# A change to a kernel

A Trainium2 kernel in Tile. Each change is traced through the code before it is run; then its result is given, and at the end why.

## The inputs

From the reference program:

~~~python
D_MODEL = 2048
BATCH = 1
SEQ = 512
DEPTH = 1
HEAD_DIM = 64
MIX_WIDTH = D_MODEL
SWA_WIDTH = 3 * MIX_WIDTH // 8
SWA_HEADS = SWA_WIDTH // HEAD_DIM
SWA_KV_HEADS = SWA_HEADS // 3
SWA_GROUP = SWA_HEADS // SWA_KV_HEADS
WINDOW = 128
SWA_BLOCK = 128
REL_BUCKETS = 32
REL_MAX_DIST = 128
GLA_WIDTH = 3 * MIX_WIDTH // 8
GLA_HEADS = 4
GLA_DV = GLA_WIDTH // GLA_HEADS
GLA_DK = GLA_DV // 2
GLA_LOWRANK = 16
GLA_CHUNK = 64
GATE_NORMALIZER = 16.0
GATE_LOG_MIN = -1.0
SB_WIDTH = MIX_WIDTH - SWA_WIDTH - GLA_WIDTH
SB_HEADS = SB_WIDTH // HEAD_DIM
SB_BLOCK = 128
D_FF = 4 * D_MODEL
RMS_EPS = 1e-6
NEG_INF = -1e30
PROJ_SIZES = (
    SWA_WIDTH, SWA_KV_HEADS * HEAD_DIM, SWA_KV_HEADS * HEAD_DIM,
    GLA_HEADS * GLA_DK, GLA_HEADS * GLA_DK, GLA_WIDTH, GLA_WIDTH, GLA_LOWRANK,
    SB_WIDTH, SB_WIDTH, SB_WIDTH,
)
PROJ_WIDTH = sum(PROJ_SIZES)
kernel_name = 'hybrid_swa_gla_stickbreak_block'
_drawn_inputs = setup_inputs
def setup_inputs(seed: int = 0) -> dict:
    key = jax.random.key(seed)
    ks = jax.random.split(key, 15)
    f32 = jnp.float32
    def nrm(k, shape, scale):
        return jax.random.normal(k, shape, f32) * scale
    def gain(k, shape):
        return 1.0 + 0.05 * jax.random.normal(k, shape, f32)
    return {
        'x': nrm(ks[0], (BATCH, SEQ, D_MODEL), 1.0),
        'norm_mix': gain(ks[1], (DEPTH, D_MODEL)),
        'w_in': nrm(ks[2], (DEPTH, D_MODEL, PROJ_WIDTH), D_MODEL ** -0.5),
        'swa_sinks': nrm(ks[3], (DEPTH, SWA_HEADS), 0.5),
        'rel_bias': nrm(ks[4], (REL_BUCKETS, SWA_HEADS), 0.5),
        'gla_gate_w': nrm(ks[5], (DEPTH, GLA_LOWRANK, GLA_HEADS * GLA_DK), GLA_LOWRANK ** -0.5),
        'gla_gate_b': nrm(ks[6], (DEPTH, GLA_HEADS * GLA_DK), 0.1),
        'gla_norm': gain(ks[7], (DEPTH, GLA_DV)),
        'swa_out_norm': gain(ks[8], (DEPTH, SWA_WIDTH)),
        'sb_out_norm': gain(ks[9], (DEPTH, SB_WIDTH)),
        'w_out': nrm(ks[10], (DEPTH, MIX_WIDTH, D_MODEL), MIX_WIDTH ** -0.5),
        'norm_mlp': gain(ks[11], (DEPTH, D_MODEL)),
        'w_mlp_in': nrm(ks[12], (DEPTH, D_MODEL, D_FF), D_MODEL ** -0.5),
        'w_mlp_out': nrm(ks[13], (DEPTH, D_FF, D_MODEL), D_FF ** -0.5),
        'norm_final': gain(ks[14], (D_MODEL,)),
    }
def setup_inputs(seed=0):
    import zlib
    import numpy as np
    out = dict(_drawn_inputs(seed))
    spreads = {}
    factors = {'swa_sinks': 5.782,
     'gla_gate_b': 4.081,
     'gla_norm': 10.212,
     'sb_out_norm': 7.697,
     'swa_out_norm': 4.263,
     'norm_mlp': 2.99}
    for name, (base, spread) in spreads.items():
        noise = np.random.default_rng([zlib.crc32(name.encode()), seed]).standard_normal(out[name].shape)
        drawn = base * np.exp(spread * noise) if base else spread * noise
        out[name] = __import__('jax').numpy.asarray(drawn.astype(out[name].dtype))
    for name, factor in factors.items():
        out[name] = (out[name] * factor).astype(out[name].dtype)
    return out
~~~

## The kernel

This version passes the check below. Parts that the changes do not touch are left out, as marked.

~~~python
import math
from contextlib import ExitStack, nullcontext
import numpy as np
import concourse.bass as bass
import concourse.tile as tile
from concourse import mybir
from concourse._compat import with_exitstack
F32 = mybir.dt.float32
F32R = mybir.dt.float32r
BF16 = mybir.dt.bfloat16
I32 = mybir.dt.int32
AF = mybir.ActivationFunctionType
ALU = mybir.AluOpType
AX = mybir.AxisListType
P = 128
SEQ = 512
NT = SEQ // P
DM = 2048
DFF = 8192
HD = 64
SWA_H = 12
SWA_KV = 4
GLA_H = 4
DK = 96
DV = 192
# ... lines 26 to 36 left out
    same = (i[:, None] // 64) == (i[None, :] // 64)
# ... lines 38 to 51 left out
    oh[32] = np.where(inside, f(0), f(NEG))
    return c, oh
@with_exitstack
def trunk(ctx, tc, x, norm_mix, w_in, sinks, rel_bias, gate_w, gate_b, gla_norm,
# ... lines 56 to 64 stand in the diff
    tp4 = ctx.enter_context(tc.tile_pool(name="tp4", bufs=4))
    sm = ctx.enter_context(tc.tile_pool(name="sm", bufs=4))
    dp = ctx.enter_context(tc.tile_pool(name="dp", bufs=1, space=bass.MemoryType.DRAM))
    pg = ctx.enter_context(tc.tile_pool(name="pg", bufs=4, space=bass.MemoryType.PSUM))
    pz = ctx.enter_context(tc.tile_pool(name="pz", bufs=4, space=bass.MemoryType.PSUM))
    def bcast(src, n, parts=P):
        return src.rearrange("(o n) -> o n", o=1).broadcast_to([parts, n])
    ident = cst.tile([P, P], F32, name="ident")
# ... lines 73 to 75 left out
    def rsqrt_mean(ss, n, width):
        v = sm.tile([P, n], F32, tag=f"v{n}", name="v")
        V.tensor_scalar(out=v, in0=ss, scalar1=1.0 / width, scalar2=EPS, op0=ALU.mult, op1=ALU.add)
        r = sm.tile([P, n], F32, tag=f"r{n}", name="r")
        G.tensor_tensor(out=r, in0=v, in1=mhalf[:, :n], op=ALU.pow)
        return r
    def split_psum(ps_ap, hi_ap, lo_ap):
        S.activation(hi_ap, ps_ap, AF.Copy)
        V.tensor_tensor(out=lo_ap, in0=ps_ap, in1=hi_ap.bitcast(F32), op=ALU.subtract)
# ... lines 85 to 87 left out
            raw = wp.tile([P, 4, 512], F32, tag="raw", name="raw", bufs=2)
# ... lines 89 to 95 left out
                hi = wp.tile([P, 2, 512], F32R, tag="whi", name="whi", bufs=3)
# ... lines 97 to 103 left out
        T.matmul(ps, lhsT=sh, rhs=mh, start=first, stop=False)
        T.matmul(ps, lhsT=sh, rhs=ml, start=False, stop=False)
        T.matmul(ps, lhsT=sl, rhs=mh, start=False, stop=last)
# ... lines 107 to 114 left out
                    banks.append(pg.tile([P, 512], F32, tag="acc", name="acc"))
# ... lines 116 to 129 left out
        for _ in gemm_steps(*args):
            pass
    fillers = {}
    def fill(n):
        while n > 0 and fillers:
            name = next(iter(fillers))
            n -= 1
            if next(fillers[name], True):
                del fillers[name]
    def finish(*names):
        while any(n in fillers for n in names):
# ... lines 141 to 161 stand in the diff
    def qkh(name, shape=(P, 512), dt=F32):
        return own("qkh", 6, name, shape, dt)
    def stage(name):
        return own("stage", 3, name)
    def values(name):
        return own("v", 2, name, (P, NT, HD))
    def junk():
        return tp4.tile([P, 512], BF16, tag="junk", name="junk", bufs=2)
# ... lines 170 to 177 left out
    for q in range(4):
# ... lines 179 to 186 left out
        for a in range(4):
            tp = pz.tile([P, 512], F32, tag="z", name="tp")
# ... lines 189 to 192 left out
            V.scalar_tensor_tensor(out=hT[q][1][:, a], in0=tp, scalar=g, in1=hT[q][0][:, a].bitcast(F32),
                                   op0=ALU.mult, op1=ALU.subtract)
        for t in range(NT):
            S.activation(junk(), xs[t], AF.Square, accum_out=ssq[:, t, q : q + 1])
    ss4 = sm.tile([P, NT], F32, tag="ss4", name="ss4")
# ... lines 198 to 205 stand in the diff
        for t in range(NT):
            diag = sb("diag", (P, P))
            V.tensor_scalar_mul(diag, ident, rt[:, t : t + 1])
            T.matmul(rp_[:, t * P : (t + 1) * P], lhsT=ones, rhs=diag, start=True, stop=True)
        V.tensor_copy(R, rp_)
    dmix = {k: dp.tile([SEQ, w], F32, name=f"dmix{k}") for k, w in ((1536, 512), (0, 512), (512, 256), (768, 256), (1024, 512))}
# ... lines 212 to 218 left out
    def copy_out(dst, src):
        ev[0] += 1
        if ev[0] % 2:
            S.copy(dst, src)
        else:
            V.tensor_copy(dst, src)
    def ev_rows(dst):
        def f(j, ps):
            tl = stage("rows")
            scale_out(tl, ps, rt[:, j : j + 1])
            nc.sync.dma_start(dst(j), tl)
        return f
    def ev_cols(dst):
        def f(j, ps):
            tl = stage("cols")
            V.tensor_tensor(out=tl, in0=ps, in1=R, op=ALU.mult)
            nc.sync.dma_start(dst[j], tl)
        return f
    def pipeline(items, stages, rate, between={}, turn=None):
        state = [dict() for _ in items]
        owed = 0.0
        for step in range(len(items) + len(stages) - 1):
            if step in between:
                between[step]()
            for si in turn or range(len(stages) - 1, -1, -1):
                k = step - si
                if 0 <= k < len(items):
                    with tc.high_priority() if si < 2 else nullcontext():
                        stages[si](state[k], *items[k])
            owed += rate
            fill(int(owed))
            owed -= int(owed)
    QS = HD ** -0.5
    dcv = dp.tile([SEQ, 512], F32, name="dcv")
    dcq, dck = ([dp.tile([P, SEQ], F32, name=f"{n}{j}") for j in range(4)] for n in ("dcq", "dck"))
    def cv_ahead(gi):
# ... lines 255 to 280 stand in the diff
    nc.sync.dma_start(oh, honehot)
    bps = pz.tile([P, 512], F32, tag="z", name="bps")
    T.matmul(bps[:SWA_H, :384], lhsT=rb, rhs=oh, start=True, stop=True)
    bv_sb = sa("bv_sb", (SWA_H, 384))
    V.tensor_copy(bv_sb, bps[:SWA_H, :384])
# ... lines 286 to 290 left out
        raw = raw2("raw2")
# ... lines 292 to 296 left out
        S.activation(qh, raw, AF.Copy, scale=QS)
        hi = slice(HD, P)
        V.scalar_tensor_tensor(out=qh[hi], in0=raw[hi], scalar=QS, in1=qh[hi].bitcast(F32),
                               op0=ALU.mult, op1=ALU.subtract)
        return qh
    def split_k(raw):
        kh = qkh("kh", dt=F32R)
        kl = qkh("kl", (HD, 512), F32R)
        S.activation(kh, raw, AF.Copy)
        V.tensor_tensor(out=kl, in0=raw[:HD], in1=kh[:HD].bitcast(F32), op=ALU.subtract)
        return kh, kl
    def qk(z, qh, qs, k, ks, last=True):
# ... lines 309 to 319 stand in the diff
        S.activation(e, e, AF.Ln, bias=1.0)
# ... lines 321 to 340 stand in the diff
    daqk = [[dp.tile([P, SEQ], F32, name=f"daqk{half}{j}") for j in range(4)] for half in range(2)]
    def aqk_block(half):
        return gemm_steps(kgroups([(O_AK + 128 * half, O_AK + 128 * half + 128), (O_AQ + 384 * half, O_AQ + 384 * half + 384)]),
                          hT, "W", ev_cols(daqk[half]))
# ... lines 345 to 351 left out
        fillers[name] = block(name)
# ... lines 353 to 368 left out
        qh, k, _ = hd[h]
# ... lines 370 to 378 left out
        V.scalar_tensor_tensor(out=e[:, :n], in0=z[:, :n], scalar=0.0, in1=e[:, :n], op0=ALU.max, op1=ALU.add)
        c = st["c"] = sa("c")
        rev = slice(n - 1, None, -1)
        V.tensor_tensor_scan(out=c[:, rev], data0=e[:, rev], data1=e[:, rev],
                             initial=0.0, op0=ALU.add, op1=ALU.bypass)
        V.tensor_tensor(out=c[:, :n], in0=z[:, :n], in1=c[:, :n], op=ALU.subtract)
# ... lines 385 to 387 left out
        tp = pz.tile([P, 512], F32, tag="z", name="wtp")
# ... lines 389 to 406 left out
    pipeline([(h, i) for h in range(SB_H) for i in range(NT)],
             [sb_load, sb_split, sb_logits, sb_weights, sb_transpose, sb_values], RSB, {}, SBT)
# ... lines 409 to 416 left out
        V.scalar_tensor_tensor(out=o, in0=o, scalar=r[:, i : i + 1], in1=gsb, op0=ALU.mult, op1=ALU.mult)
# ... lines 418 to 420 left out
    lsp = sa("lsp", (P, 16, 2 * LR), F32R)
    S.activation(lsp[:, :, 0:LR], lraw, AF.Copy)
    V.tensor_tensor(out=lsp[:, :, LR:], in0=lraw, in1=lsp[:, :, 0:LR].bitcast(F32), op=ALU.subtract)
    lps = pz.tile([P, 512], F32, tag="z", name="lps")
    for k in range(16):
# ... lines 426 to 555 stand in the diff
        if ip:
            return
        g = h // 3
        blk = daqk[h // 6]
# ... lines 560 to 563 left out
        bias = own("bias", 2, "bias", (P, 256))
# ... lines 565 to 577 left out
        mx, nm, den = sw[h // 2]
        qh, bias = qb[h]
# ... lines 580 to 595 left out
        mx, nm, den = sw[h // 2]
# ... lines 597 to 602 left out
        tp = pz.tile([P, 512], F32, tag="z", name="ptp")
# ... lines 604 to 613 left out
    def sw_values(st, h, ip):
# ... lines 615 to 619 left out
        for u in range(2):
            i = 2 * ip + u
            c = i * P + hu * HD
            for j in range(2 if i else 1):
                s = u * 256 + j * P
                T.matmul(o[:, c : c + HD], lhsT=st["pT"][:, s : s + P], rhs=v[:, max(i - 1, 0) + j],
                         start=(hu == 0 and i == 0 and j == 0), stop=(hu == 1 and i == NT - 1 and j == 1),
                         skip_group_check=True)
        if hu == 0 or ip == 0:
            return
        mx, nm, den = sw[hq]
        es = sm.tile([P, NT, 2], F32, tag="es", name="es")
        pair = sinkb[:, h - 1 : h + 1].rearrange("p (o a) -> p o a", o=1).broadcast_to([P, NT, 2])
        V.tensor_tensor(out=es, in0=pair, in1=mx, op=ALU.subtract)
        S.activation(es, es, AF.Exp)
        V.tensor_tensor(out=es, in0=es, in1=den, op=ALU.add)
        V.reciprocal(es, es)
        for i in range(NT):
# ... lines 638 to 648 stand in the diff
    ss = sm.tile([P, NT, 2], F32, tag="ss8", name="ss8")
    for i in range(NT):
        for c in range(2):
            S.activation(junk()[:, :384], oa[i][:, c * 384 : (c + 1) * 384], AF.Square, accum_out=ss[:, i, c : c + 1])
    ssr = sm.tile([P, NT], F32, tag="ss4", name="ss4")
    V.reduce_sum(ssr, ss, axis=AX.X)
    r = rsqrt_mean(ssr, NT, 768)
    for i in range(NT):
        for c in range(2):
            o = oa[i][:, c * 384 : (c + 1) * 384]
# ... lines 659 to 669 stand in the diff
    nbank = [-1]
    def bank(name):
        if nbank[0] < 0:
            if name != "Y":
                return pg.tile([P, 512], F32, tag="acc", name=name)
# ... lines 675 to 679 left out
    def add(out_, a, b, eng=G):
        eng.tensor_tensor(out=out_, in0=a, in1=b, op=ALU.add)
    def sub(out_, a, b, eng=G):
        eng.tensor_tensor(out=out_, in0=a, in1=b, op=ALU.subtract)
    ORDER = ("A11", "S1", "S2", "A12", "S3", "S4", "A22")
    ORDER0 = ("A11", "A12", "S1", "S2", "S4", "S3", "A22")
    def t_operands(quad, order, ahead=True, before=None):
        b11, b12, b21, b22 = ([quad(i, j, h) for h in range(2)] for i in (1, 2) for j in (1, 2))
        shape = [P, b11[0].shape[1], b11[0].shape[2]]
# ... lines 689 to 691 left out
        t1 = []
        src = {"A11": b11, "S1": t1, "S2": b11, "A12": b21, "S3": b12, "S4": b22, "A22": b21}
        for p in order:
            if before:
                before(p)
            with tc.high_priority() if ahead else nullcontext():
                res = []
                for half in src[p]:
                    hi = wp.tile(shape, F32R, tag="whi", name="whi", bufs=3)
                    lo = wp.tile(shape, F32R, tag="wlo", name="wlo", bufs=3)
                    S.activation(hi, half, AF.Copy)
# ... lines 703 to 709 stand in the diff
                if p == max("S1", "A12", key=order.index):
                    diff(b21, b21, b11)
            yield p, res
    def raw_tiles(srcs):
# ... lines 714 to 716 left out
                raw = (wp, rp)[i // 2].tile([P, 4, 512], F32, tag="raw", name="raw", bufs=2)
# ... lines 718 to 720 left out
    def strassen(quad, sops, mm, nb, after, order=ORDER, before=None, by_rows=False, ahead=True):
        X = Y = Z = None
        for p, wt in t_operands(quad, order, ahead, before):
            if p == "A11":
                X = dst = [bank("X") for _ in range(nb)]
            elif p == "S1":
                Z = dst = [bank("Z") for _ in range(nb)]
            elif p == "A12":
                Y = dst = [bank("Y") for _ in range(nb)]
# ... lines 730 to 736 left out
    def row_group(acc, sops, wsrc, k1, k2, done=None, order=ORDER, rscale=None, before=None):
        for np_ in range(2):
            raws = raw_tiles([wsrc[k : k + 512, n * 1024 + np_ * 512 : n * 1024 + np_ * 512 + 512]
                              for k in (k1, k2) for n in range(2)])
            def quad(i, j, h):
                return raws[2 * (i - 1) + j - 1][:, 2 * h : 2 * h + 2]
            def mm(dst, s, wt, h, start, rows):
                (sh, sl, _), (wh, wl) = s, wt
                for u in rows:
                    us = slice(u * P, (u + 1) * P)
                    for k in range(2):
                        kc = 2 * h + k
                        T.matmul(dst[u], lhsT=sh[:, kc, us], rhs=wh[:, k], start=start and k == 0, stop=False, skip_group_check=True)
                        T.matmul(dst[u], lhsT=sh[:, kc, us], rhs=wl[:, k], start=False, stop=False, skip_group_check=True)
                        T.matmul(dst[u], lhsT=sl[:, kc, us], rhs=wh[:, k], start=False, stop=h == 1 and k == 1, skip_group_check=True)
            def after(p, X, Y, Z, rows):
                todo = {"A11": (X, 0, 0), "S1": (Z, 1, 1), "S2": (X, 0, 1), "A12": (Y, 0, 0),
                        "S3": (X, 1, 1), "S4": (Z, 0, 1), "A22": (X, 1, 0)}[p]
                bk, th, nh = todo
                for u in rows:
                    a = acc[2 * th + u][nh][:, np_ * 512 : np_ * 512 + 512]
                    if rscale:
                        V.scalar_tensor_tensor(out=a, in0=bk[u], scalar=rscale[2 * th + u], in1=a, op0=ALU.mult, op1=ALU.add)
                    else:
                        V.tensor_tensor(out=a, in0=bk[u], in1=a, op=ALU.add)
# ... lines 762 to 768 stand in the diff
    def will_free(*names_ops):
        places.extend(op[2] for op in names_ops)
    def split_bank(ps, hi, lo):
        S.activation(hi, ps, AF.Copy)
        V.tensor_tensor(out=lo, in0=ps, in1=hi.bitcast(F32), op=ALU.subtract)
    def nat_transpose(nat, op, u):
        ps = bank("tp")
        for k in range(4):
            T.transpose(out=ps[:, k * P : (k + 1) * P], in_=nat[:, k * P : (k + 1) * P], identity=ident)
        us = slice(u * P, (u + 1) * P)
# ... lines 779 to 811 stand in the diff
                src = dmix[k0 + c0]
# ... lines 813 to 839 stand in the diff
    up_ops = {}
    xsq = [sm.tile([P, 4], F32, tag="ssq4", name="xsq") for _ in range(NT)]
    AT = {"A11": (0, 0), "A12": (0, 1), "A21": (1, 0), "A22": (1, 1)}
    part = {}
    def chunks(name, h):
        th, nh = AT[name]
        for k2 in range(0, 4, 2):
            ps = bank("tp")
# ... lines 848 to 860 left out
        hi, lo, _ = up_op(name, h, pools)
        S.activation(hi, src, AF.Copy)
        V.tensor_tensor(out=lo, in0=src, in1=hi.bitcast(F32), op=ALU.subtract)
# ... lines 864 to 869 left out
    def plain_op(name, h, pool, *pools):
        f = temp(name, h, pool)
        for k, ps, g in chunks(name, h):
            S.activation(f[:, k], ps, AF.Copy, scale=g)
        sum_op(name, h, f, *pools)
    def a21(h, pool, *pools):
        t1, t3 = part["A22", h], temp("S3", h, pool)
        a = list(chunks("A21", h))
        for k, ps, g in a:
            V.scalar_tensor_tensor(out=t1[:, k], in0=ps, scalar=g, in1=t1[:, k], op0=ALU.mult, op1=ALU.add)
        sum_op("S1", h, t1, *pools)
        for k, ps, g in a:
            V.scalar_tensor_tensor(out=t3[:, k], in0=ps, scalar=g, in1=part["A11", h][:, k], op0=ALU.mult, op1=ALU.subtract)
# ... lines 883 to 890 left out
    def s3_op(h, *pools):
        t = part["S3", h]
        hi, lo, _ = up_op("S3", h, pools)
        S.activation(hi, t, AF.Copy, scale=-1.0)
        V.scalar_tensor_tensor(out=lo, in0=t, scalar=-1.0, in1=hi.bitcast(F32), op0=ALU.mult, op1=ALU.subtract)
# ... lines 896 to 904 stand in the diff
    }
    BEFORE = {
        "S1": lambda: a21(1, s1, s3, s3, False),
        "S2": lambda: (s2_op(0, s1, s1, True), s2_op(1, s1, s1, True)),
# ... lines 909 to 913 left out
        V.reduce_sum(ss, sq[t], axis=AX.X)
        v = cst.tile([P, 1], F32, name=f"r2{t}")
        V.tensor_scalar(out=v, in0=ss, scalar1=1.0 / DM, scalar2=EPS, op0=ALU.mult, op1=ALU.add)
# ... lines 917 to 920 left out
        V.reduce_sum(ss, sq[t], axis=AX.X)
        return rsqrt_mean(ss, 1, DM)
    FINAL = {"A12": (0, 0), "S3": (1, 1), "S4": (0, 1), "A22": (1, 0)}
    def squares(sq, t, nh, np_):
        junk = tp4.tile([P, 512], BF16, tag="junk", name="junk", bufs=2)
        S.activation(junk, acc[t][nh][:, np_ * 512 : np_ * 512 + 512], AF.Square,
                     accum_out=sq[t][:, 2 * np_ + nh : 2 * np_ + nh + 1])
    def x2_done(p, np_, rows):
# ... lines 929 to 931 left out
            return
        th, nh = FINAL[p]
        cs = slice(np_ * 512, np_ * 512 + 512)
        for u in rows:
# ... lines 936 to 942 stand in the diff
    NG = DFF // 1024
    da = [dp.tile([1024, SEQ], F32, name=f"da{g}") for g in range(NG)]
    for b in range(DFF // 512):
        raws = raw_tiles([w1[k * 512 : (k + 1) * 512, b * 512 : (b + 1) * 512] for k in range(4)])
# ... lines 947 to 960 left out
        def finish(th, nh):
            v = view(th, nh)
            G.tensor_tensor(out=v, in0=v, in1=v, op=ALU.mult)
# ... lines 964 to 992 left out
    def y_done(p, np_, rows):
# ... lines 994 to 996 left out
        cs = slice(np_ * 512, np_ * 512 + 512)
        for u in rows:
            t = 2 * th + u
            squares(fsq, t, nh, np_)
            eng = V if np_ and p == "A22" else G
# ... lines 1002 to 1005 left out
        if np_ and p == "S3":
            finish_rows(0)
            finish_rows(1)
# ... lines 1009 to 1028 stand in the diff
        sops = down_operands(g)
        if g == 0:
            acc = load_acc(lambda t, nh: dx2[t][nh])
        if g == NG - 1:
# ... lines 1033 to 1040 left out
def kernel(**inputs):
# ... lines 1042 to 1045 left out
    def add(name, a):
        arrays[name] = a
        args.append(nc.dram_tensor(name, a.shape, mybir.dt.from_np(a.dtype), kind="ExternalInput").ap())
# ... lines 1049 to 1058 left out
    args.append(nc.dram_tensor("out", (SEQ, DM), F32, kind="ExternalOutput").ap())
# ... lines 1060 to 1063 left out
~~~

## The check

Each version is built for the chip and then run in the instruction-level simulator with its race detector on. The run must end, and the outputs must be finite and agree with the reference within bounds. A version can fail by a data race, a semaphore race, a deadlock, NaN or inf, wrong values, a read of memory that it has not written, or a refusal by the build. The simulator fills memory that was never written with NaN and refuses most reads of bytes that still belong to an earlier tile. Tile gives a tile its slot at its first write; tiles of one tag take their slots in the order in which the code first writes them, while other ready work may be reordered; a deadlock over slots is found when the kernel is built.

## Change 1, to the kernel above

~~~diff
--- before.py
+++ after.py
@@ -56,9 +56,9 @@
           swa_norm, sb_norm, w_out, norm_mlp, w1, w2, norm_final, hconst, honehot, out):
     nc = tc.nc
     V, S, G, T = nc.vector, nc.scalar, nc.gpsimd, nc.tensor
-    BLOCKS = ("avr", "b0", "b1", "b2", "aq0", "aq1", "br")
-    RSB, RGL, RSW = 1.3, 4.0, 1.0
-    SBT = GLT = SWT = None
+    BLOCKS = ("aq0", "avr", "b0", "aq1", "b1", "b2", "br")
+    RSB, RGL, RSW = 1.3, 3.0, 1.2
+    SBT, GLT, SWT = range(6), None, None
     S.preload_act_table_set("natural_log_exp_and_others")
     cst = ctx.enter_context(tc.tile_pool(name="cst", bufs=1))
     wp = ctx.enter_context(tc.tile_pool(name="wp", bufs=2))
@@ -141,21 +141,20 @@
             fill(1)
     ph1 = ExitStack()
     hp = ph1.enter_context(tc.tile_pool(name="hp", bufs=4, side="right"))
-    p0 = ph1.enter_context(tc.tile_pool(name="p0", bufs=1))
-    ps = ph1.enter_context(tc.tile_pool(name="ps", bufs=1))
-    pr = ph1.enter_context(tc.tile_pool(name="pr", bufs=1))
-    p1 = ph1.enter_context(tc.tile_pool(name="p1", bufs=1))
+    pa = ph1.enter_context(tc.tile_pool(name="pa", bufs=1))
+    pb = ph1.enter_context(tc.tile_pool(name="pb", bufs=1))
+    pc = ph1.enter_context(tc.tile_pool(name="pc", bufs=1))
     def new_h(name):
         return (hp.tile([P, 4, 512], F32R, tag="hh", name=name + "h"),
                 hp.tile([P, 4, 512], F32R, tag="hl", name=name + "l"))
     def t4k(name, shape):
         return tp4.tile(list(shape), F32, tag="t", name=name)
     def sa(name, shape=(P, 512), dt=F32):
-        return ps.tile(list(shape), dt, tag="sa", name=name, bufs=6)
+        return pc.tile(list(shape), dt, tag="sa", name=name, bufs=6)
     def sb(name, shape=(P, 384), dt=F32):
-        return p0.tile(list(shape), dt, tag="sb", name=name, bufs=6)
+        return pb.tile(list(shape), dt, tag="sb", name=name, bufs=6)
     def own(tag, bufs, name, shape=(P, 512), dt=F32):
-        pool = ps if tag in ("raw2", "qkh", "v", "bias") else p0 if tag == "bqk" else pr if tag == "stage" else p1
+        pool = pa if tag in ("raw2", "qkh", "v", "bias") else pc if tag == "avst" else pb
         return pool.tile(list(shape), dt, tag=tag, name=name, bufs=bufs)
     def raw2(name):
         return own("raw2", 3, name)
@@ -198,8 +197,8 @@
     V.reduce_sum(ss4, ssq, axis=AX.X)
     rt = cst.tile([P, NT], F32, name="rt")
     V.tensor_copy(rt, rsqrt_mean(ss4, NT, DM))
-    R = pr.tile([P, SEQ], F32, name="R")
-    ones = p1.tile([P, P], F32, name="ones")
+    R = pa.tile([P, SEQ], F32, name="R")
+    ones = pc.tile([P, P], F32, name="ones")
     V.memset(ones, 1.0)
     def spread_rows():
         rp_ = pz.tile([P, 512], F32, tag="z", name="rps")
@@ -255,26 +254,26 @@
         return cv_weights[gi] if gi in cv_weights else weights(cv_groups[gi])
     gemm_block(cv_groups, hT, "A", ev_rows(lambda j: dcv[j * P : (j + 1) * P]), cv_ahead)
     spread_rows()
-    con = p1.tile([P, 2 * P + 2], F32, name="con")
+    con = pb.tile([P, 2 * P + 2], F32, name="con")
     nc.sync.dma_start(con, hconst[:, P : 3 * P + 2])
     tri = con[:, 0:P]
     later = con[:, P : 2 * P]
     ind = con[:, 2 * P : 2 * P + 2]
     negf = sb("negf", (P, P))
     nc.sync.dma_start(negf, hconst[:, 3 * P + 2 :])
-    identb = p0.tile([P, P], BF16, name="identb")
-    negb = p0.tile([P, P], BF16, name="negb")
+    identb = pc.tile([P, P], BF16, name="identb")
+    negb = pc.tile([P, P], BF16, name="negb")
     V.tensor_copy(identb, ident)
     V.tensor_copy(negb, negf)
-    sinkb = ps.tile([P, SWA_H], F32, name="sinkb")
+    sinkb = pc.tile([P, SWA_H], F32, name="sinkb")
     nc.sync.dma_start(sinkb, bcast(sinks, SWA_H))
-    ggla = p1.tile([P, DV], F32, name="ggla")
+    ggla = pb.tile([P, DV], F32, name="ggla")
     nc.sync.dma_start(ggla, bcast(gla_norm, DV))
-    gw2 = p1.tile([33, 384], F32, name="gw2")
+    gw2 = pb.tile([33, 384], F32, name="gw2")
     nc.sync.dma_start(gw2[0:16], gate_w)
     nc.sync.dma_start(gw2[16:32], gate_w)
     nc.sync.dma_start(gw2[32:33], gate_b.rearrange("(o n) -> o n", o=1))
-    rb = p1.tile([33, SWA_H], F32, name="rb")
+    rb = pc.tile([33, SWA_H], F32, name="rb")
     nc.sync.dma_start(rb[0:32], rel_bias)
     V.memset(rb[32:33], 1.0)
     oh = sa("oh", (33, 384))
@@ -309,11 +308,13 @@
         kh, kl = k
         T.matmul(z, lhsT=qh[:, qs], rhs=kh[:, ks], start=True, stop=False, skip_group_check=True)
         T.matmul(z, lhsT=qh[:HD, qs], rhs=kl[:, ks], start=False, stop=last, skip_group_check=True)
-    dsil = [dp.tile([P, 256], F32, name=f"dsil{t}") for t in range(NT)]
-    dob = [dp.tile([P, 512], F32, name=f"dob{t}") for t in range(NT)]
+    dsil = [dp.tile([P, 768], F32, name=f"dsil{t}") for t in range(NT)]
     dav = dp.tile([SEQ, 256], F32, name="dav")
-    def silu(j, ps, b):
-        e = own("bv", 3, "sil", (P, 384))[:, :256]
+    dob = [dp.tile([P, 768], F32, name=f"dob{t}") for t in range(NT)]
+    def silu_rows(j, ps, c0):
+        n = ps.shape[1]
+        tl = stage("silu")
+        b, e = tl[:, :n], tl[:, 256 : 256 + n]
         V.tensor_scalar_mul(b, ps, rt[:, j : j + 1])
         S.activation(e, b, AF.Abs)
         S.activation(e, e, AF.Exp, scale=-1.0)
@@ -321,20 +322,15 @@
         V.scalar_tensor_tensor(out=e, in0=b, scalar=0.0, in1=e, op0=ALU.min, op1=ALU.subtract)
         S.activation(e, e, AF.Exp)
         V.tensor_tensor(out=e, in0=b, in1=e, op=ALU.mult)
-        return e
+        nc.sync.dma_start(dsil[j][:, c0 : c0 + n], e)
     def ev_avr(j, ps):
         a = own("avst", 1, "av", (P, 256))
         S.activation(a, ps[:, :256], AF.Copy, scale=rt[:, j : j + 1])
         nc.sync.dma_start(dav[j * P : (j + 1) * P], a)
-        nc.sync.dma_start(dsil[j], silu(j, ps[:, 256:], own("bqk", 3, "br", (P, 384))[:, :256]))
+        silu_rows(j, ps[:, 256:], 0)
     def ev_br(j, ps):
         for u in range(2):
-            cs = slice(u * 256, (u + 1) * 256)
-            e = silu(j, ps[:, cs], own("ob", 3, "br", (P, 384))[:, :256])
-            o = own("ob", 3, "ob", (P, 384))[:, :256]
-            nc.sync.dma_start(o, dob[j][:, cs])
-            G.tensor_tensor(out=e, in0=o, in1=e, op=ALU.mult)
-            nc.sync.dma_start(dmix[1024][j * P : (j + 1) * P, cs], e)
+            silu_rows(j, ps[:, u * 256 : (u + 1) * 256], 256 + u * 256)
     dbc = [[dp.tile([P, 512], F32, name=f"dbc{i}{t}") for t in range(NT)] for i in range(3)]
     def b_block(i):
         return gemm_steps(kgroups([(O_BQ + i * 512, O_BQ + (i + 1) * 512)]), hT, "A", ev_rows(lambda j: dbc[i][j]))
@@ -426,130 +422,9 @@
         ah, al = hT[k // 4]
         T.matmul(lps[: 2 * LR], lhsT=lsp[:, k], rhs=ah[:, k % 4], start=(k == 0), stop=False)
         T.matmul(lps[: 2 * LR], lhsT=lsp[:, k], rhs=al[:, k % 4], start=False, stop=(k == 15))
-    blr = p0.tile([33, 512], F32, tag="blr", name="blr")
+    blr = pb.tile([33, 512], F32, tag="blr", name="blr")
     V.memset(blr[32:33], 1.0)
     V.tensor_tensor(out=blr[0:32], in0=lps[0:32], in1=R[0:32], op=ALU.mult)
-    def b_rows(tag, name, t, c0):
-        tl = own(tag, 3, name, (P, 384))
-        a = 0
-        while a < 384:
-            i, c = divmod(c0 + a, 512)
-            n = min(384 - a, 512 - c)
-            nc.sync.dma_start(tl[:, a : a + n], dbc[i][t][:, c : c + n])
-            a += n
-        return tl
-    trim = tri.bitcast(I32).rearrange("p (o q) -> p o q", o=1).broadcast_to([P, 4, P])
-    gst = [None]
-    def gl_load(st, t):
-        st["bq"], st["bk"] = b_rows("bqk", "bq", t, 0), b_rows("bqk", "bk", t, 384)
-    def gl_gates(st, t):
-        ts = slice(t * P, (t + 1) * P)
-        zp = pz.tile([P, 512], F32, tag="z", name="gate")
-        T.matmul(zp[:, :384], lhsT=blr[:, ts], rhs=gw2, start=True, stop=True)
-        g = sb("g")
-        S.activation(g, zp[:, :384], AF.Abs)
-        S.activation(g, g, AF.Exp, scale=-1.0)
-        S.activation(g, g, AF.Ln, bias=1.0)
-        V.scalar_tensor_tensor(out=g, in0=zp[:, :384], scalar=0.0, in1=g, op0=ALU.min, op1=ALU.subtract)
-        V.tensor_scalar(out=g, in0=g, scalar1=1.0 / 16.0, scalar2=-1.0, op0=ALU.mult, op1=ALU.max)
-        bp = pz.tile([P, 512], F32, tag="z", name="bcum")
-        T.matmul(bp[:, :384], lhsT=tri, rhs=g, start=True, stop=True)
-        qd, ki, ke = st["qd"], st["ki"], st["ke"] = sb("qd"), sb("ki"), sb("ke")
-        S.activation(qd, bp[:, :384], AF.Exp)
-        S.activation(ki, bp[:, :384], AF.Exp, scale=-1.0)
-        V.scalar_tensor_tensor(out=qd, in0=st["bq"], scalar=DK ** -0.5, in1=qd, op0=ALU.mult, op1=ALU.mult)
-        G.tensor_tensor(out=ki, in0=st["bk"], in1=ki, op=ALU.mult)
-        lp = pz.tile([P, 512], F32, tag="z", name="blater")
-        T.matmul(lp[:, :384], lhsT=later, rhs=g, start=True, stop=True)
-        for h in range(GLA_H):
-            T.matmul(lp[:DK, 384 + 2 * h : 386 + 2 * h], lhsT=g[:, h * DK : (h + 1) * DK], rhs=ind, start=True, stop=True)
-        S.activation(ke, lp[:, :384], AF.Exp)
-        dec = st["dec"] = sm.tile([P, 8], F32, tag="dec", name="dec")
-        S.activation(dec[:DK], lp[:DK, 384:392], AF.Exp)
-        G.tensor_tensor(out=ke, in0=st["bk"], in1=ke, op=ALU.mult)
-    def gl_scores(st, t):
-        if t:
-            load_v(st, t)
-        for nm in ("qd", "ki"):
-            tp = pz.tile([P, 512], F32, tag="z", name="gtp")
-            for h in range(GLA_H):
-                T.transpose(out=tp[:DK, h * P : (h + 1) * P], in_=st[nm][:, h * DK : (h + 1) * DK], identity=ident)
-            dT = st[nm + "T"] = t4k("dT", (P, 512))
-            copy_out(dT[:DK], tp[:DK])
-        sp = pz.tile([P, 512], F32, tag="z", name="sp")
-        for h in range(GLA_H):
-            hs = slice(h * P, (h + 1) * P)
-            T.matmul(sp[:, hs], lhsT=st["kiT"][:DK, hs], rhs=st["qdT"][:DK, hs], start=True, stop=True)
-        sc = st["sc"] = sa("sc")
-        G.memset(sc, 0.0)
-        V.copy_predicated(sc.rearrange("p (h q) -> p h q", q=P), trim, sp.rearrange("p (h q) -> p h q", q=P))
-    def load_v(st, t):
-        st["bv"] = b_rows("bv", "bva", t, 768), b_rows("bv", "bvb", t, 1152)
-    def gl_values(st, t):
-        if t == 0:
-            load_v(st, t)
-        prev = []
-        ke, dec, qdT, sc = (st[n] for n in ("ke", "dec", "qdT", "sc"))
-        for c in range(2):
-            state = gst[0]
-            prev.append(state)
-            if t == NT - 1 and c == 1:
-                break
-            cs = slice(c * 64, c * 64 + 64)
-            new = tp4.tile([DK, 768], F32, tag="t1", name="st", bufs=2)
-            for pr, vt in enumerate(st["bv"]):
-                dsp = pz.tile([P, 512], F32, tag="z", name="dsp")
-                for u in range(2):
-                    h = 2 * pr + u
-                    us = slice(u * DV, (u + 1) * DV)
-                    T.matmul(dsp[:DK, us], lhsT=ke[cs, h * DK : (h + 1) * DK], rhs=vt[cs, us], start=True, stop=True)
-                for u in range(2):
-                    h = 2 * pr + u
-                    hv = slice(h * DV, (h + 1) * DV)
-                    us = slice(u * DV, (u + 1) * DV)
-                    if state is None:
-                        V.tensor_copy(new[:, hv], dsp[:DK, us])
-                    else:
-                        V.scalar_tensor_tensor(out=new[:, hv], in0=state[:, hv], scalar=dec[:DK, 2 * h + c : 2 * h + c + 1],
-                                               in1=dsp[:DK, us], op0=ALU.mult, op1=ALU.add)
-            gst[0] = new
-        ssb = sm.tile([P, GLA_H], F32, tag="ssb", name="ssb")
-        ob = []
-        for pr, vt in enumerate(st["bv"]):
-            o = pz.tile([P, 512], F32, tag="z", name="oB")
-            for u in range(2):
-                h = 2 * pr + u
-                us = slice(u * DV, (u + 1) * DV)
-                hv = slice(h * DV, (h + 1) * DV)
-                T.matmul(o[:, us], lhsT=sc[:, h * P : (h + 1) * P], rhs=vt[:, us], start=(u == 0), stop=False,
-                         skip_group_check=True)
-                for c in range(2):
-                    if prev[c] is not None:
-                        cs = slice(c * 64, c * 64 + 64)
-                        T.matmul(o[cs, us], lhsT=qdT[:DK, h * P + c * 64 : h * P + c * 64 + 64], rhs=prev[c][:, hv],
-                                 start=False, stop=(u == 1 and c == 1), skip_group_check=True)
-            for u in range(2):
-                h = 2 * pr + u
-                S.activation(junk()[:, :DV], o[:, u * DV : (u + 1) * DV], AF.Square, accum_out=ssb[:, h : h + 1])
-            obp = own("ob", 3, "ob", (P, 384))
-            V.tensor_copy(obp, o[:, :384])
-            ob.append(obp)
-        st["ob"], st["r"] = ob, rsqrt_mean(ssb, GLA_H, DV)
-        st["sil"] = own("gsil", 1, "sil", (P, 256))
-        nc.sync.dma_start(st["sil"], dsil[t])
-    def gl_out(st, t):
-        ts = slice(t * P, (t + 1) * P)
-        for h in range(GLA_H):
-            a = st["ob"][h // 2][:, h % 2 * DV : h % 2 * DV + DV]
-            V.scalar_tensor_tensor(out=a, in0=a, scalar=st["r"][:, h : h + 1], in1=ggla, op0=ALU.mult, op1=ALU.mult)
-        a, b = st["ob"]
-        G.tensor_tensor(out=a[:, :256], in0=a[:, :256], in1=st["sil"], op=ALU.mult)
-        nc.sync.dma_start(dmix[768][ts], a[:, :256])
-        nc.sync.dma_start(dob[t][:, :128], a[:, 256:])
-        nc.sync.dma_start(dob[t][:, 128:], b)
-    finish("avr", "b0", "b1")
-    pipeline([(t,) for t in range(NT)], [gl_load, gl_gates, gl_scores, gl_values, gl_out], RGL,
-             {3: lambda: finish("b2")}, GLT)
     oa = [t4k("oa", (P, 768)) for _ in range(NT)]
     kv, qb, sw, oA = {}, {}, {}, {}
     def sw_load(st, h, ip):
@@ -638,11 +513,10 @@
             V.tensor_tensor(out=oa[i][:, hq * P : (hq + 1) * P].rearrange("p (a d) -> p a d", a=2),
                             in0=o[:, i * P : (i + 1) * P].rearrange("p (a d) -> p a d", a=2),
                             in1=es[:, i].rearrange("p (a o) -> p a o", o=1).broadcast_to([P, 2, HD]), op=ALU.mult)
-    finish("aq0")
+    finish("aq0", "avr")
     pipeline([(h, ip) for h in range(SWA_H) for ip in range(2)],
              [sw_load, sw_split, sw_logits, sw_probs, sw_transpose, sw_values],
              RSW, {12: lambda: finish("aq1")}, SWT)
-    finish(*fillers)
     gswa = [sa("gswa", (P, 384)) for _ in range(2)]
     for c in range(2):
         nc.sync.dma_start(gswa[c], bcast(swa_norm[c * 384 : (c + 1) * 384], 384))
@@ -659,11 +533,142 @@
             V.scalar_tensor_tensor(out=o, in0=o, scalar=r[:, i : i + 1], in1=gswa[c], op0=ALU.mult, op1=ALU.mult)
         nc.sync.dma_start(dmix[0][i * P : (i + 1) * P], oa[i][:, :512])
         nc.sync.dma_start(dmix[512][i * P : (i + 1) * P], oa[i][:, 512:])
+    def b_rows(tag, name, t, c0):
+        tl = own(tag, 3, name, (P, 384))
+        a = 0
+        while a < 384:
+            i, c = divmod(c0 + a, 512)
+            n = min(384 - a, 512 - c)
+            nc.sync.dma_start(tl[:, a : a + n], dbc[i][t][:, c : c + n])
+            a += n
+        return tl
+    trim = tri.bitcast(I32).rearrange("p (o q) -> p o q", o=1).broadcast_to([P, 4, P])
+    gst = [None]
+    def gl_load(st, t):
+        st["bq"], st["bk"] = b_rows("bqk", "bq", t, 0), b_rows("bqk", "bk", t, 384)
+    def gl_gates(st, t):
+        ts = slice(t * P, (t + 1) * P)
+        zp = pz.tile([P, 512], F32, tag="z", name="gate")
+        T.matmul(zp[:, :384], lhsT=blr[:, ts], rhs=gw2, start=True, stop=True)
+        g = sb("g")
+        S.activation(g, zp[:, :384], AF.Abs)
+        S.activation(g, g, AF.Exp, scale=-1.0)
+        S.activation(g, g, AF.Ln, bias=1.0)
+        V.scalar_tensor_tensor(out=g, in0=zp[:, :384], scalar=0.0, in1=g, op0=ALU.min, op1=ALU.subtract)
+        V.tensor_scalar(out=g, in0=g, scalar1=1.0 / 16.0, scalar2=-1.0, op0=ALU.mult, op1=ALU.max)
+        bp = pz.tile([P, 512], F32, tag="z", name="bcum")
+        T.matmul(bp[:, :384], lhsT=tri, rhs=g, start=True, stop=True)
+        qd, ki, ke = st["qd"], st["ki"], st["ke"] = sb("qd"), sb("ki"), sb("ke")
+        S.activation(qd, bp[:, :384], AF.Exp)
+        S.activation(ki, bp[:, :384], AF.Exp, scale=-1.0)
+        V.scalar_tensor_tensor(out=qd, in0=st["bq"], scalar=DK ** -0.5, in1=qd, op0=ALU.mult, op1=ALU.mult)
+        G.tensor_tensor(out=ki, in0=st["bk"], in1=ki, op=ALU.mult)
+        lp = pz.tile([P, 512], F32, tag="z", name="blater")
+        T.matmul(lp[:, :384], lhsT=later, rhs=g, start=True, stop=True)
+        for h in range(GLA_H):
+            T.matmul(lp[:DK, 384 + 2 * h : 386 + 2 * h], lhsT=g[:, h * DK : (h + 1) * DK], rhs=ind, start=True, stop=True)
+        S.activation(ke, lp[:, :384], AF.Exp)
+        dec = st["dec"] = sm.tile([P, 8], F32, tag="dec", name="dec")
+        S.activation(dec[:DK], lp[:DK, 384:392], AF.Exp)
+        G.tensor_tensor(out=ke, in0=st["bk"], in1=ke, op=ALU.mult)
+    def gl_scores(st, t):
+        if t:
+            load_v(st, t)
+        both = t4k("dT", (P, 2, 512))
+        for u, nm in enumerate(("qd", "ki")):
+            tp = pz.tile([P, 512], F32, tag="z", name="gtp")
+            for h in range(GLA_H):
+                T.transpose(out=tp[:DK, h * P : (h + 1) * P], in_=st[nm][:, h * DK : (h + 1) * DK], identity=ident)
+            dT = st[nm + "T"] = both[:, u]
+            copy_out(dT[:DK], tp[:DK])
+        sp = pz.tile([P, 512], F32, tag="z", name="sp")
+        for h in range(GLA_H):
+            hs = slice(h * P, (h + 1) * P)
+            T.matmul(sp[:, hs], lhsT=st["kiT"][:DK, hs], rhs=st["qdT"][:DK, hs], start=True, stop=True)
+        sc = st["sc"] = t4k("sc", (P, 512))
+        G.memset(sc, 0.0)
+        V.copy_predicated(sc.rearrange("p (h q) -> p h q", q=P), trim, sp.rearrange("p (h q) -> p h q", q=P))
+    def load_v(st, t):
+        st["bv"] = b_rows("bv", "bva", t, 768), b_rows("bv", "bvb", t, 1152)
+    def gl_values(st, t):
+        if t == 0:
+            load_v(st, t)
+        prev = []
+        ke, dec, qdT, sc = (st[n] for n in ("ke", "dec", "qdT", "sc"))
+        for c in range(2):
+            state = gst[0]
+            prev.append(state)
+            if t == NT - 1 and c == 1:
+                break
+            cs = slice(c * 64, c * 64 + 64)
+            new = pb.tile([DK, 768], F32, tag="st", name="st", bufs=2)
+            for pr, vt in enumerate(st["bv"]):
+                dsp = pz.tile([P, 512], F32, tag="z", name="dsp")
+                for u in range(2):
+                    h = 2 * pr + u
+                    us = slice(u * DV, (u + 1) * DV)
+                    T.matmul(dsp[:DK, us], lhsT=ke[cs, h * DK : (h + 1) * DK], rhs=vt[cs, us], start=True, stop=True)
+                for u in range(2):
+                    h = 2 * pr + u
+                    hv = slice(h * DV, (h + 1) * DV)
+                    us = slice(u * DV, (u + 1) * DV)
+                    if state is None:
+                        V.tensor_copy(new[:, hv], dsp[:DK, us])
+                    else:
+                        V.scalar_tensor_tensor(out=new[:, hv], in0=state[:, hv], scalar=dec[:DK, 2 * h + c : 2 * h + c + 1],
+                                               in1=dsp[:DK, us], op0=ALU.mult, op1=ALU.add)
+            gst[0] = new
+        ssb = sm.tile([P, GLA_H], F32, tag="ssb", name="ssb")
+        ob = []
+        for pr, vt in enumerate(st["bv"]):
+            o = pz.tile([P, 512], F32, tag="z", name="oB")
+            for u in range(2):
+                h = 2 * pr + u
+                us = slice(u * DV, (u + 1) * DV)
+                hv = slice(h * DV, (h + 1) * DV)
+                T.matmul(o[:, us], lhsT=sc[:, h * P : (h + 1) * P], rhs=vt[:, us], start=(u == 0), stop=False,
+                         skip_group_check=True)
+                for c in range(2):
+                    if prev[c] is not None:
+                        cs = slice(c * 64, c * 64 + 64)
+                        T.matmul(o[cs, us], lhsT=qdT[:DK, h * P + c * 64 : h * P + c * 64 + 64], rhs=prev[c][:, hv],
+                                 start=False, stop=(u == 1 and c == 1), skip_group_check=True)
+            for u in range(2):
+                h = 2 * pr + u
+                S.activation(junk()[:, :DV], o[:, u * DV : (u + 1) * DV], AF.Square, accum_out=ssb[:, h : h + 1])
+            obp = own("ob", 3, "ob", (P, 384))
+            V.tensor_copy(obp, o[:, :384])
+            ob.append(obp)
+        st["ob"], st["r"] = ob, rsqrt_mean(ssb, GLA_H, DV)
+    def gl_out(st, t):
+        ts = slice(t * P, (t + 1) * P)
+        for h in range(GLA_H):
+            a = st["ob"][h // 2][:, h % 2 * DV : h % 2 * DV + DV]
+            V.scalar_tensor_tensor(out=a, in0=a, scalar=st["r"][:, h : h + 1], in1=ggla, op0=ALU.mult, op1=ALU.mult)
+        for pr in range(2):
+            nc.sync.dma_start(dob[t][:, pr * 384 : (pr + 1) * 384], st["ob"][pr])
+    def gate_out(t):
+        ts = slice(t * P, (t + 1) * P)
+        sil = own("gsil", 1, "sil", (P, 768))
+        nc.sync.dma_start(sil, dsil[t])
+        a = [own("ob", 3, "ob", (P, 384)) for _ in range(2)]
+        for pr in range(2):
+            nc.sync.dma_start(a[pr], dob[t][:, pr * 384 : (pr + 1) * 384])
+            G.tensor_tensor(out=a[pr], in0=a[pr], in1=sil[:, pr * 384 : (pr + 1) * 384], op=ALU.mult)
+        nc.sync.dma_start(dmix[768][ts], a[0][:, :256])
+        nc.sync.dma_start(dmix[1024][ts, :128], a[0][:, 256:])
+        nc.sync.dma_start(dmix[1024][ts, 128:], a[1])
+    finish("b0", "b1")
+    pipeline([(t,) for t in range(NT)], [gl_load, gl_gates, gl_scores, gl_values, gl_out], RGL,
+             {3: lambda: finish("b2")}, GLT)
+    finish(*fillers)
+    for t in range(NT):
+        gate_out(t)
     ph1.close()
     s1 = ctx.enter_context(tc.tile_pool(name="s1", bufs=16, side="right", reuse_waits="tile"))
     s3 = ctx.enter_context(tc.tile_pool(name="s3", bufs=4, side="right", reuse_waits="tile"))
-    s4 = ctx.enter_context(tc.tile_pool(name="s4", bufs=1, side="right", reuse_waits="tile"))
-    s2 = ctx.enter_context(tc.tile_pool(name="s2", bufs=9, side="right", reuse_waits="tile"))
+    s2 = ctx.enter_context(tc.tile_pool(name="s2", bufs=10, side="right", reuse_waits="tile"))
+    pt = ctx.enter_context(tc.tile_pool(name="pt", bufs=2, reuse_waits="tile"))
     rp = ctx.enter_context(tc.tile_pool(name="rp", bufs=2, reuse_waits="tile"))
     def slot(pool, name, shape, dt=F32):
         return pool.tile(list(shape), dt, tag="s", name=name)
@@ -703,7 +708,7 @@
                     V.tensor_tensor(out=lo, in0=half, in1=hi.bitcast(F32), op=ALU.subtract)
                     res.append((hi, lo))
                 if p == order[order.index("S1") - 1]:
-                    t1.extend(tp4.tile(shape, F32, tag="t1", name="t1", bufs=2) for _ in range(2))
+                    t1.extend(pt.tile(shape, F32, tag="t1", name="t1", bufs=2) for _ in range(2))
                     diff(t1, b12, b11)
                     diff(b12, b22, b12)
                     diff(b11, b22, t1)
@@ -762,7 +767,7 @@
                 if done:
                     done(p, np_, rows)
             strassen(quad, sops, mm, 2, after, order, None if np_ else before, by_rows=done and np_)
-    places = [(s1, s1, True)] * 7 + [(s1, s2, True)] + [(s2, s2, True)] * 3
+    places = [(s1, s1, True)] * 7 + [(s2, s2, True)] * 4
     def new_op():
         pool = places.pop(0)
         return slot(pool[0], "sh", (P, 4, 256), F32R), slot(pool[1], "sl", (P, 4, 256), F32R), pool
@@ -779,33 +784,31 @@
         split_bank(ps.rearrange("p (k q) -> p k q", q=P), op[0][:, :, us], op[1][:, :, us])
     def load_acc(src):
         rows = []
-        acc_pool = {(0, 0): s4, (1, 0): s1, (2, 0): s2, (3, 0): s2}
+        acc_pool = {(0, 0): s1, (1, 0): s1, (2, 0): s2, (3, 0): s2}
         for t in range(NT):
             rows.append([slot(acc_pool.get((t, nh), s3), "acc", (P, 1024)) for nh in range(2)])
             for nh in range(2):
                 nc.sync.dma_start(rows[t][nh], src(t, nh))
         return rows
-    def s_operands(a, put, spare, eng, order=ORDER):
-        def each(f, o, x, y):
-            for u, tiles in enumerate(zip(o, x, y)):
-                f(*tiles, eng[u % len(eng)])
-        t = []
-        for p in order:
-            if p == "S1":
-                each(sub, a[1, 1], a[1, 1], a[2, 1])
-                each(add, a[2, 1], a[2, 1], a[2, 2])
-            elif p == "S2":
-                t.extend(spare())
-                each(sub, t, a[2, 2], a[1, 1])
-            elif p == "S4":
-                each(sub, a[1, 2], a[1, 2], t)
-            put(p, {"A11": a[1, 1], "S1": a[2, 1], "S2": t, "A12": a[1, 2], "S3": a[1, 1],
-                    "S4": a[1, 2], "A22": a[2, 2]}[p])
-            yield p
-    QUADS = ((1, 1), (2, 1), (2, 2), (1, 2))
-    def mixed_operands(k1, k2, tile_=lambda n: tp4.tile([P, 2, 512], F32, tag="t", name=n), spare=None):
-        a, sops = {}, {}
-        for i, j in QUADS:
+    def s_operands(load, place, put, eng):
+        a11, a21, a22 = load(1, 1), load(2, 1), load(2, 2)
+        s1_ = place("s1")
+        add(s1_, a21, a22, eng)
+        sub(a21, a11, a21, eng)
+        a12 = load(1, 2)
+        yield
+        yield put("A11", a11)
+        yield put("S1", s1_)
+        sub(a11, s1_, a11, eng)
+        yield put("S2", a11)
+        yield put("A22", a22)
+        yield put("S3", a21)
+        yield put("A12", a12)
+        sub(a12, a12, a11, eng)
+        yield put("S4", a12)
+    def mixed_operands(k1, k2, eng, tile_=lambda n: tp4.tile([P, 2, 512], F32, tag="t", name=n)):
+        sops = {}
+        def load(i, j):
             n = tile_("nat")
             k0, c0 = (k1, k2)[j - 1], 0
             while c0 < 512:
@@ -813,27 +816,28 @@
                 w = src.shape[1]
                 nc.sync.dma_start(n[:, :, c0 : c0 + w], src[(i - 1) * 256 : i * 256].rearrange("(u p) c -> p u c", p=P))
                 c0 += w
-            a[i, j] = [n]
-        def put(name, tiles):
+            return n
+        def put(name, tile):
             op = sops[name] = new_op()
             for u in range(2):
-                nat_transpose(tiles[0][:, u], op, u)
-        steps = s_operands(a, put, lambda: [(spare or tile_)("spare")], (G if k1 else V,))
-        def ready(p):
-            assert next(steps) == p
-            if p == ORDER[-1]:
-                will_free(*(sops[p] for p in ORDER))
-        return sops, ready
-    with tc.high_priority():
-        sops, ready = mixed_operands(1536, 1024, lambda n: slot(s3, n, (P, 2, 512)), lambda n: slot(s1, n, (P, 2, 512)))
+                nat_transpose(tile[:, u], op, u)
+        steps = s_operands(load, tile_, put, eng)
+        next(steps)
+        yield sops
+        yield from steps
+        will_free(*(sops[p] for p in ORDER))
+    steps = mixed_operands(1536, 0, G, lambda n: slot(s3, n, (P, 2, 512)))
+    sops = next(steps)
     def first_ops(p):
-        for q in {"A11": ORDER[:1], "S1": ORDER[1:]}.get(p, ()):
-            ready(q)
+        if p == "A11":
+            next(steps)
+        elif p == "S1":
+            list(steps)
     acc = load_acc(lambda t, nh: x[t * P : (t + 1) * P, nh * 1024 : (nh + 1) * 1024])
-    row_group(acc, sops, w_out, 1536, 1024, before=first_ops)
-    sops, ready = mixed_operands(0, 512)
-    for p in ORDER:
-        ready(p)
+    row_group(acc, sops, w_out, 1536, 0, before=first_ops)
+    steps = mixed_operands(512, 1024, V)
+    sops = next(steps)
+    list(steps)
     dx2 = [[dp.tile([P, 1024], F32, name=f"dx2{t}{nh}") for nh in range(2)] for t in range(NT)]
     gm = cst.tile([P, 16], F32, name="gm")
     nc.sync.dma_start(gm, norm_mlp)
@@ -896,9 +900,9 @@
     ENG = ((G, G), (G, G))
     STEPS = {
         (0, "A22"): lambda: (plain_op("A11", 0, None, s1, s1, True), plain_op("A12", 0, None, s1, s1, True)),
-        (1, "A11"): lambda: plain_op("A22", 0, s2, s1, s2, True),
+        (1, "A11"): lambda: plain_op("A22", 0, s2, s2, s2, True),
         (1, "A12"): lambda: plain_op("A11", 1, s2, s1, s1, True),
-        (1, "S1"): lambda: a21(0, s4, s2, s2, True),
+        (1, "S1"): lambda: a21(0, s1, s2, s2, True),
         (1, "S2"): lambda: None,
         (1, "S4"): lambda: plain_op("A12", 1, s2, s1, s1, True),
         (1, "S3"): lambda: plain_op("A22", 1, s2, s1, s1, True),
@@ -936,7 +940,7 @@
             t = 2 * th + u
             nc.sync.dma_start(dx2[t][nh][:, cs], acc[t][nh][:, cs])
             squares(xsq, t, nh, np_)
-    row_group(acc, sops, w_out, 0, 512, x2_done, ORDER0)
+    row_group(acc, sops, w_out, 512, 1024, x2_done, ORDER0)
     def up_operand(p):
         if p in BEFORE:
             BEFORE[p]()
@@ -1009,20 +1013,19 @@
     places = [op[2] for p in ORDER for op in up_ops[p] if op[2][2]]
     r2 = [row_rms2(xsq, t) for t in range(NT)]
     def down_operands(g):
-        a, sops = {}, {}
-        for i, j in QUADS:
-            if g == 0 and j == 2:
-                v = slot(s2, "av", (P, 4, 256))
-            else:
-                v = tp4.tile([P, 4, 256], F32, tag="t", name="av")
+        sops = {}
+        def place(name):
+            return tp4.tile([P, 4, 256], F32, tag="t", name=name)
+        def load(i, j):
+            v = slot(s2, "av", (P, 4, 256)) if g == 0 and j == 2 else place("av")
             k0 = (j - 1) * 512
             nc.sync.dma_start(v, da[g][k0 : k0 + 512, (i - 1) * 256 : i * 256].rearrange("(k p) q -> p k q", p=P))
-            a[i, j] = [v]
-        def put(name, tiles):
+            return v
+        def put(name, tile):
             op = sops[name] = new_op()
-            S.activation(op[0], tiles[0], AF.Copy)
-            V.tensor_tensor(out=op[1], in0=tiles[0], in1=op[0].bitcast(F32), op=ALU.subtract)
-        list(s_operands(a, put, lambda: [tp4.tile([P, 4, 256], F32, tag="t", name="av")], (G,)))
+            S.activation(op[0], tile, AF.Copy)
+            V.tensor_tensor(out=op[1], in0=tile, in1=op[0].bitcast(F32), op=ALU.subtract)
+        list(s_operands(load, place, put, G))
         will_free(*(sops[p] for p in ORDER))
         return sops
     for g in range(NG):
~~~

### Trace

1. Hunks in order.
 - `BLOCKS` and rates: filler order becomes aq0, avr, b0, aq1, b1, b2, br; `SBT = range(6)`.
 - Pools p0/ps/pr/p1 become pa/pb/pc; `own` reroutes tags; R, ones, con, identb, negb, sinkb, ggla, gw2, rb and blr move.
 - `silu_rows` uses one `stage` tile and writes `dsil` [128,768]; `dob` becomes [128,768].
 - The GLA code moves behind SWA; `dT` becomes one [128,2,512] tile, `sc` moves to tp4, the state to pb tag `st`, and `gate_out` is new.
 - s4 is removed, s2 gets 10 slots, and pt holds `t1`.
 - `places`, `acc_pool`, `s_operands`, `mixed_operands`, `down_operands`, the `row_group` pairs and two `STEPS` entries change.

2. Space. Phase 1 loses tag `t1` in tp4 (2 x 4096 = 8192 B). It gains `st` (2 x 768 x 4 = 6144 B) and `gsil` growth (3072 - 1024 = 2048 B), so the net is 0. Phase 2 loses `t1` in tp4 and gains pt, 8192 B each. The s slots were 16+4+1+9 = 30 and are 16+4+10 = 30. No growth shows, and the other tiles only change pool inside the same `ph1`, except `sc`, which moves to tp4.

3. Pipeline turn. With `range(6)`, stage 0 of item s is emitted before stage 5 of item s-5. Each stage of an item still falls one step later, so data order holds. Could a slot cycle form? A load that needs a slot whose last reader is emitted later merely waits, since other ready work may be placed first. Printed `sa` tiles in this phase include `c`; with about three tiles per item, six slots cover two steps. Most SB stage bodies are left out, so this rests on the printed part.

4. Filler order. `finish("aq0", "avr")` precedes SWA. At step 12, item 12 has h = 6, the first to read `daqk[1]`, and `between[12]` runs `finish("aq1")` first. GLA reads `dbc[0]` and `dbc[1]` in `gl_load`; `finish("b0", "b1")` precedes it. `load_v` first runs at step 3, where `finish("b2")` is called before the stages. `finish(*fillers)` completes br before `gate_out`, so all 768 columns of `dsil` have a writer.

5. `silu_rows`. The tile is [128,512]; n = 256 gives b = 0:256 and e = 256:512, which are disjoint. The result is b * exp(min(b,0) - ln(1+exp(-|b|))), as before. avr writes columns 0:256, br 256:512 and 512:768. `gate_out` multiplies `dob` columns 0:384 and 384:768 with the same columns of `sil`, then sends 0:256 to `dmix[768]`, 256:384 to `dmix[1024][:, :128]` and 384:768 to the rest. This matches the removed mapping. The GpSimd operands are all SBUF, so the rule the Trainium skill states, that GpSimd cannot reach PSUM, is kept.

6. GLA tiles. `oa` holds all four tp4 `t` slots until the `dmix` DMAs, which precede GLA. Each t then takes two (`dT`, `sc`), so two trips fit. `both[:, u]` is [128,512] and both halves are written on `[:DK]` before the score matmul.
 State with two slots: at c = 1, `new` needs the slot of `prev[0]`, whose last reader is the later `oB` matmul. Is that a cycle? `oB` needs sc, vt, qdT and prev, not the new state. PSUM z then holds dsp x 2 and oB x 2, four of four, so it moves on.

7. Operand algebra. S1 = A21+A22; a21 becomes A11-A21 = S3; a11 becomes S1-A11 = S2, after `put("A11", a11)`; S4 = A12-S2 after `put("A12", a12)`. The old S2 was A22-(A11-A21), the same. The pairs (1536,0) and (512,1024) match in `mixed_operands` and `row_group`.

8. Five tiles in four slots. a11, a21, a22 and s1 fill s3; the DMA of a12 needs a fifth. Could it need a11, which is read last by `sub(a12, a12, a11)`? Slots come from a free pool, and s1 is released after `put("S1")` and `sub(a11, s1_, a11)`, neither of which reads a12. The four s3 `acc` tiles follow a12 and are first used after S1, when `list(steps)` has emitted every put. The same holds in tp4 for the second operands and for g > 0 below. At g = 0 two come from s2.

9. s1 and s2 counts. First operands: 14 in s1, plus acc 2 = 16. Second: A11, S1, S2, A22 take 8 of s2, plus acc 2 = 10; S3, A12, S4 take freed s1 places.

10. `STEPS` at np_ = 1, order A11, A12, S1, S2, S4, S3, A22. s2 is full at the start. A11 frees 2: the A22 temp and its hi. The lo and the `A11` h=1 temp wait for S1 (A12's operand now sits in s1). Does that hold PSUM against S1? The two `tp` banks of `chunks("A11", 1)` stay full until S1's matmuls end, while S1 needs two Z banks. Held are X 2 and tp 2, since Y is read out before those transposes; eight banks leave 4 for Z. If `tp`, X and Z all came from pg's four slots, this would lock. The printed branch returns pg only while `nbank[0] < 0` and name is not "Y"; the rest of `bank` is left out. A Y has been allocated in row group 1, so a spread over both pools by then is likely but not shown.

11. Rest of the sequence: S2's two go to S1_0 hi and lo; the A12_1 and A22_1 temps wait for A22's operand. The A22 matmuls accumulate into X, already allocated, so they can finish. Demand is 8 and freed is 8, with no leftover wait.

12. Weighing. Values, DRAM order and space close on printed lines. The riskiest new accesses are the late s2 slots of step 10, where a build deadlock is possible if banks are scarcer than counted, and the five-in-four tiles, closed by the release of s1. A pass is the likelier forecast, with deadlock as the main alternative.

Verdict before the run: it passes the check (chance of passing: 66 in 100).

### Result

The version passed the check.

## Why change 1 passed

A near version deadlocked:

~~~text
DeadlockException: Deadlock detected!
Tile raw_5528 (needed by I-5529, InstDMACopy from kernel.py::723) is waiting for a slot of tag 'raw' (without tag= or offset=, a tile's tag is its name) of pool 'rp' (bufs=2); all of that tag's slots are held by raw_5150, raw_5152.
Tile raw_5524 (needed by I-5525, InstDMACopy from kernel.py::723) is waiting for a slot of tag 'raw' (without tag= or offset=, a tile's tag is its name) of pool 'wp' (bufs=2); all of that tag's slots are held by raw_5146, raw_5148.
Tile acc_5143 (needed by I-5145, InstDMACopy from kernel.py::791) is waiting for a slot of tag 's' of pool 's3' (bufs=4); all of that tag's slots are held by acc_5131, acc_5135, acc_5139, nat_5121.
[cut]
~~~

From that version to this one:

~~~diff
--- before.py
+++ after.py
@@ -796,4 +796,5 @@
         add(s1_, a21, a22, eng)
         sub(a21, a11, a21, eng)
+        a12 = load(1, 2)
         yield
         yield put("A11", a11)
@@ -803,5 +804,4 @@
         yield put("A22", a22)
         yield put("S3", a21)
-        a12 = load(1, 2)
         yield put("A12", a12)
         sub(a12, a12, a11, eng)
~~~

The place most easily broken is pool `s3`: `bufs=4`, yet the first `s_operands` run uses five tiles there (a11, a21, a22, s1, a12), and `load_acc` then adds the four `acc[t][1]` tiles of the same tag.

Slots of one tag are granted in the code's write order. Here `a12 = load(1, 2)` precedes the bare `yield`, so it runs under `sops = next(steps)`, ahead of `load_acc`. a12 takes the first slot freed; no reader of s1, a22 or a21 needs a12. With a12 loaded, `sub(a12, a12, a11, eng)` can run and a11 is released too, and a12 itself after `put("S4", a12)`, so every acc gets a slot.

In the near version the load stood after `put("S3", a21)`, reached only in `list(steps)`, after `load_acc`. Three acc tiles took the slots of s1, a22 and a21. The fourth, `acc_5143`, waited for a11's, whose last reader is that `sub`, which needs a12, queued behind `acc_5143`. The message shows exactly this: three acc tiles and `nat_5121` hold `s3`. That `nat_5121` is a11 is likely, since the message does not name it; the two `raw` waits are likely downstream.

The deciding rule, first writes of a tag in code order, is the stated Tile rule, borne out by the message.

On a chip. No chip run of this version is shown, and a pass in the simulator leaves that open.

The trace in hindsight. Step 8 decided it: "The four s3 `acc` tiles follow a12" is exactly what the near version lacked; s1's release without a12 holds in both versions. No step's conclusion is false, but the sentence in step 3 that a load needing a slot "whose last reader is emitted later merely waits" is too broad as a rule: in the near version `acc_5143` waited for such a slot and the build locked, because that reader needed a tile queued behind `acc_5143`. Recounted: 14 + 2 = 16 slots in `s1`, 8 + 2 = 10 in `s2`, and a later `s2` demand of 3 + 1 + 2 + 1 + 1 = 8 against 8 freed. Step 3 rested on a guess ("about three tiles per item") with most stage bodies left out; step 10 rested on the left-out part of `bank`, and steps 10 and 11 on left-out helper bodies. The pass settles those deadlock doubts for the build: no slot cycle arose from `range(6)` or from the late `s2` slots.

To carry over. When a change moves a tile's load relative to other tiles of its tag, list that tag's first writes in code order, and check that no earlier-queued tile waits for a slot whose last reader needs a later-queued one.
